# A change to a kernel

A Trainium2 kernel in Tile. Each change is traced through the code before it is run; then its result is given, and at the end why.

## The inputs

From the reference program:

~~~python
D_MODEL = 1024
BATCH = 1
SEQ = 512
DEPTH = 1
N_META = 16
D_MIX = 2 * D_MODEL
D_SSD = D_MIX // 2
SSD_HEAD_DIM = 64
SSD_HEADS = D_SSD // SSD_HEAD_DIM
SSD_GROUPS = 2
SSD_HEADS_PER_GROUP = SSD_HEADS // SSD_GROUPS
SSD_STATE = 128
SSD_CONV = 4
SSD_CHUNK = 256
D_XBC = D_SSD + 2 * SSD_GROUPS * SSD_STATE
D_S5 = D_MIX - D_SSD
S5_GROUP_WIDTH = 16
S5_GROUPS = D_S5 // S5_GROUP_WIDTH
S5_STATE = 64
D_FF = 4 * D_MODEL
D_IN_PROJ = D_SSD + D_XBC + SSD_HEADS + D_S5
NORM_EPS = 1e-5
DT_MIN = 0.001
DT_MAX = 0.1
_first_inputs = first_inputs
_narrow_inputs = first_inputs
DEPTH_2 = 2
CTX_LEN = 256
GRID_W = 64
CONV_DIM = 512
CONV_K = 31
NA_HEADS = 8
HEAD_DIM = 64
NA_DIM = NA_HEADS * HEAD_DIM
NA_KH_MAX = 8
NA_KW = 16
ROPE_THETA = 10000.0
FFN_DIM = 2816
FFN_CONV_K = 3
N_BRANCH = 2
EPS = 1e-6
GLU_END = 2 * CONV_DIM
QKV_END = GLU_END + 3 * NA_DIM
IN_DIM = QKV_END + N_BRANCH * D_MODEL
_drawn_inputs = setup_inputs
def setup_inputs(seed=0):
    out = dict(first_inputs(seed))
    for name, value in second_inputs(seed + 1).items():
        if name != "x":
            out[name + "_2"] = value
    return out
def setup_inputs(seed=0):
    import zlib
    import numpy as np
    out = dict(_drawn_inputs(seed))
    spreads = {}
    factors = {'lam_re': 6.675,
     'ctx_2': 2.748,
     'norm1_g_2': 8.0,
     'conv_dw_b_2': 8.0,
     'conv_ln_g_2': 8.0,
     'conv_ln_b_2': 8.0,
     'na_rpb_2': 8.0,
     'norm2_g_2': 6.392,
     'ffn_dw_b_2': 6.896,
     'final_norm_g_2': 2.837}
    for name, (base, spread) in spreads.items():
        noise = np.random.default_rng([zlib.crc32(name.encode()), seed]).standard_normal(out[name].shape)
        drawn = base * np.exp(spread * noise) if base else spread * noise
        out[name] = jnp.asarray(drawn.astype(out[name].dtype))
    for name, factor in factors.items():
        out[name] = (out[name] * factor).astype(out[name].dtype)
    return out
~~~

## The kernel

This version passes the check below. Parts that the changes do not touch are left out, as marked.

~~~python
from itertools import chain
import numpy as np
import concourse.bacc as bacc
import concourse.bass as bass
import concourse.tile as tile
from concourse import mybir
from concourse.bass_utils import run_bass_kernel_spmd
F32 = mybir.dt.float32
F32R = mybir.dt.float32r
I32 = mybir.dt.int32
AF = mybir.ActivationFunctionType
ALU = mybir.AluOpType
AX = mybir.AxisListType
PSUM = bass.MemoryType.PSUM
DRAM = bass.MemoryType.DRAM
P = 128
META = 16
SEQ = 512
TOK = META + SEQ
HALF = TOK // 2
NCH = TOK // 8
D = 1024
CTX = 256
FFN = 2816
FT = FFN // P
S5U = (0, 2, 4, 6, 1, 3, 5, 7)
CHUNKS = [(0, META)] + [(META + P * i, P) for i in range(4)]
MAGIC = 12582912.0
TWO_PI = 6.283185307179586
def feat(v):
    v = np.asarray(v)
    return np.ascontiguousarray(v.reshape(-1, P).T)
def wpack(w, kt=8, cols=P):
    k, n = w.shape
    return np.ascontiguousarray(
        w.reshape(k // (kt * P), kt, P, n // cols, cols).transpose(0, 3, 2, 1, 4)
    ).reshape(k // (kt * P), n // cols, P, kt * cols)
def wpack_list(w, kts, cols=P):
    out, r = [], 0
    for kt in kts:
        out.append(wpack(w[r * P:(r + kt) * P], kt, cols)[0])
        r += kt
    return out
VEC_FIELDS = [
# ... lines 45 to 51 left out
VEC = {}
# ... lines 53 to 56 left out
NVEC = _o
NVEC1 = VEC["final"][0]
ROWV = {"dt_bias": (0, 16), "a_log": (16, 16), "d_ssd": (32, 16), "log_step": (48, 64),
        "lam_re": (112, 64), "lam_im": (176, 64)}
NROW = 240
CST = {"ident": (0, 128), "tri": (128, 128), "perm": (256, 128), "ones": (384, 128),
       "cidx": (512, 66), "sgn": (578, 1), "kidx": (579, 9)}
NCST = 588
# ... lines 65 to 95 left out
    br, bi, cr, ci = bt(x["b_re"]), bt(x["b_im"]), ct(x["c_re"]), ct(x["c_im"])
# ... lines 97 to 128 left out
BANDS = [0, 8, 24, 32]
KTS = [6, 6, 6, 4]
MTS = [7, 7, 6, 6, 6]
def rope_tables():
    f = np.float32
    inv = f(10000.0) ** (-np.arange(0, 32, 2, dtype=f) / f(32))
    t = np.arange(SEQ)
    ang = [(p.astype(f)[:, None] * inv[None, :]).astype(f) for p in (t // 64, t % 64)]
    cos, sin = np.zeros((P, SEQ), f), np.zeros((P, SEQ), f)
    for p in range(P):
        d = p % 64
        a = ang[d // 32][:, d % 16]
        cos[p] = np.cos(a)
        sin[p] = np.sin(a) * f(-1 if d % 32 < 16 else 1)
    return cos, sin
# ... lines 144 to 157 left out
    return np.stack(out, axis=1)
class Builder:
    AHEAD = 100
    CONV = (600, 300)
    ADALOW, CXCONV = 0, 0
    RAW = 2
    HL = 3
    TABLES = 5
    ADA1 = 12
    PACE = {"ada": 0.55, "mix": 1.1}
    KEEP = 8
    SPLIT = 70
    CV = ((), (0, 1), (2, 3), (), ())
    SC = 0
    UB = (1, 0)
    MB = 0
    GL = (1, 2, 1, 2, 2)
    ORDER = "xPPxSPxSxPSxPxSPSzPSxxPSxzxxSrrzrxdrzrrrre"
    NF = (1, 0)
    SIDE = (1, 2, 2)
    FILL = (2, 2, 2, 2)
    def __init__(self, tc, I, out, tap=None):
        self.tc, self.nc, self.I, self.out = tc, tc.nc, I, out
        self.tapf = tap
        self.count = 0
        self.alt = False
    def tap(self, name, ap):
        if self.tapf:
            self.tapf(self, name, ap)
    def W(self, name, *idx, cols=1024, part=0, tags=None):
# ... lines 188 to 193 left out
        with self.tc.high_priority(offset=self.AHEAD):
            raw = self.wp.tile([P, 1024], F32, tag="raw", name=f"raw{i}", bufs=self.RAW)[:, :cols]
            nc.sync.dma_start(raw, src[:, part * cols:(part + 1) * cols])
        with self.tc.high_priority(offset=self.SPLIT):
            part = lambda k: (
                self.wp.tile([P, 1024], F32R, tag="w" + k, name=f"w{k}{i}", bufs=self.HL)[:, :cols]
# ... lines 200 to 205 left out
    def mm3(self, ps, w, x, first, last):
        mm = self.nc.tensor.matmul
        mm(ps, w[0], x[0], start=first, stop=False)
        mm(ps, w[0], x[1], start=False, stop=False)
        mm(ps, w[1], x[0], start=False, stop=last)
    def gemm(self, w, xs, segs, first=True, last=True, m=P):
        n = len(xs)
        for k in range(n):
            c = slice(k * m, (k + 1) * m)
            for ps, s in segs:
                self.mm3(ps, (w[0][:, c], w[1][:, c]), (xs[k][0][:, s], xs[k][1][:, s]),
                         first and k == 0, last and k == n - 1)
    def a(self, name, dt=F32, cols=TOK, tag="a"):
        if tag == "vp":
            self.alt = not self.alt
            tag = "vb" if self.alt else "p"
        size, bufs = self.tags[tag]
        if tag in ("b4", "s2"):
            return getattr(self, tag)(name, cols)
        return self.ap.tile([P, size], dt, tag=tag, name=name, bufs=bufs)[:, :cols]
    def b4(self, name, cols=1152):
        return self.bp.tile([P, 1152], F32, tag="b4", name=name, bufs=self.B4)[:, :cols]
    def s2(self, name, cols=TOK, dt=F32):
        return self.bp.tile([P, 576], dt, tag="s2", name=name, bufs=self.S2)[:, :cols]
    def gps(self, name):
        return self.gp.tile([P, 512], F32, tag="g", name=name)
    def bank(self, name, i):
        return (self.mps if self.UB[i] else self.gps)(name)
    def mps(self, name):
        return self.mp.tile([P, 512], F32, tag="m", name=name)
    def small(self, name, cols, dt=F32):
        return self.sp.tile([P, self.SM], dt, tag="sm", name=name)[:, :cols]
    def split(self, name, src, scale=None, cols=SEQ, tag="a"):
        nc = self.nc
        if self.tags.get(tag, (SEQ,))[0] >= 2 * cols and cols <= SEQ // 2:
            both = self.a(name, F32R, 2 * cols, tag)
            hi, lo = both[:, :cols], both[:, cols:]
        else:
            hi = self.a(name + "h", F32R, cols, tag)
            lo = self.a(name + "l", F32R, cols, tag)
        if scale is None:
            nc.scalar.copy(hi, src)
            nc.vector.tensor_sub(lo, src, hi.bitcast(F32))
        else:
            nc.scalar.activation(hi, src, AF.Copy, scale=scale)
            nc.vector.scalar_tensor_tensor(lo, src, scale, hi.bitcast(F32),
                                           op0=ALU.mult, op1=ALU.subtract)
        return hi, lo
    def rsqrt(self, name, src, scale, eps):
        V = self.nc.vector
# ... lines 256 to 261 left out
        V.tensor_scalar(t, v.bitcast(I32), 1, None, op0=ALU.logical_shift_right)
# ... lines 263 to 269 left out
    def run(self, steps, fill=lambda: None):
        while True:
            try:
                next(steps)
            except StopIteration as e:
                return e.value
            fill()
    def sumsq(self, *args, **kw):
        self.run(self.sumsq_steps(*args, **kw))
    def sumsq_steps(self, name, xs, n, ps, tag, slices=None, base=0, square=True, scale=None,
# ... lines 280 to 283 left out
        K = len(xs)
# ... lines 285 to 310 left out
        ps, o, base = None, 0, 0
# ... lines 312 to 324 left out
    def C(self, name):
        o, n = CST[name]
        return self.cst[:, o:o + n]
    def vec(self, name, i, n=1):
        o, _ = VEC[name]
        if o < NVEC1:
            return self.vect[:, o + i:o + i + n]
        return self.vect2[:, o - NVEC1 + i:o - NVEC1 + i + n]
    def row(self, name):
        o, n = ROWV[name]
        return self.rowv[:, o:o + n]
    def exp_acc(self, name, x, n):
        V = self.nc.vector
# ... lines 338 to 343 left out
        V.tensor_scalar(k, xc, 1.4426950408889634, MAGIC, op0=ALU.mult, op1=ALU.add)
        V.tensor_scalar(k, k, MAGIC, None, op0=ALU.subtract)
# ... lines 346 to 350 left out
        V.tensor_scalar(ki, k, 127.0, None, op0=ALU.add)
        V.tensor_scalar(ki, ki, 23, None, op0=ALU.logical_shift_left)
        V.scalar_tensor_tensor(p, p, 1.0, ki.bitcast(F32), op0=ALU.add, op1=ALU.mult)
        return p
    def setup(self):
        nc = self.nc
        self.cst = self.kp.tile([P, NCST], F32, name="cst")
        self.vect = self.kp.tile([P, NVEC1], F32, name="vect")
        self.rowv = self.bp.tile([P, NROW], F32, name="rowv")
        self.hT = [self.kp.tile([P, TOK], F32, name=f"hT{k}") for k in range(8)]
# ... lines 361 to 364 left out
        self.vect2 = self.kp.tile([P, NVEC - NVEC1], F32, name="vect2")
# ... lines 366 to 368 left out
    def in_proj(self):
        nc = self.nc
        V, A, T = nc.vector, nc.scalar, nc.tensor
        xs = []
        pss = self.mps("ss1")
# ... lines 374 to 378 left out
        rs = self.bp.tile([P, 8], F32, name="rs1k")
        A.copy(rs[:, :5], y)
        self.rs1 = rs
        rsb = self.bp.tile([P, TOK], F32, name="rsb1")
# ... lines 383 to 385 left out
        self.uD = [self.dp.tile([P, TOK], F32, name=f"uD{m}") for m in range(8)]
        self.yD = [self.dp.tile([P, SEQ], F32, name=f"yD{m}") for m in range(8)]
# ... lines 388 to 403 left out
    def dt_proj(self):
        nc = self.nc
        V, A, T = nc.vector, nc.scalar, nc.tensor
        hs = [slice(0, HALF), slice(HALF, TOK)]
        w = self.W("w_dt", 0, cols=128)
        ps = [self.gps(f"dt_{i}") for i in range(2)]
# ... lines 410 to 424 left out
        A.activation(e, e, AF.Exp, scale=-1.0)
        V.tensor_scalar(z, e, 2.0, None, op0=ALU.add)
# ... lines 427 to 432 left out
        V.scalar_tensor_tensor(q, q, 1.0, z, op0=ALU.add, op1=ALU.mult)
        dt = self.bp.tile([P, 80], F32, name="dt")
        V.tensor_scalar(dt, v, 0.0, None, op0=ALU.max)
        V.scalar_tensor_tensor(dt, q, 2.0, dt, op0=ALU.mult, op1=ALU.add)
        self.dt = dt
    def dt_scan(self):
        nc = self.nc
        V, A, T = nc.vector, nc.scalar, nc.tensor
# ... lines 441 to 443 left out
        dta = self.bp.tile([P, 80], F32, name="dta")
# ... lines 445 to 452 left out
        acs = self.bp.tile([P, 160], F32, name="acs")
        A.copy(acs, pa[:, :160])
        ex = self.bp.tile([P, 240], F32, name="acsx")
# ... lines 456 to 458 left out
        dte = self.bp.tile([P, 80], F32, name="dte")
# ... lines 460 to 465 left out
        self.aD = self.dp.tile([64, P], F32, name="aD")
# ... lines 467 to 470 left out
    def xbc_proj(self, f):
        nc = self.nc
        V, A = nc.vector, nc.scalar
        hs = [slice(0, HALF), slice(HALF, TOK)]
        w = self.W("w_xbc", f)
        ps = [self.gps(f"xbc{f}_{i}") for i in range(2)]
        self.gemm(w, self.xs, [(ps[i][:, :HALF], hs[i]) for i in range(2)])
        xr = self.bp.tile([P, TOK + 3], F32, tag="xr", name=f"xr{f}", bufs=2)
# ... lines 479 to 517 left out
    def ssd_chunk(self, i):
        nc = self.nc
        V, A, T = nc.vector, nc.scalar, nc.tensor
        o, n = CHUNKS[i]
        ident = self.C("ident")
# ... lines 523 to 603 left out
    def ssd_out(self):
        T = self.nc.tensor
# ... lines 606 to 616 left out
    def s5_tables(self):
        nc = self.nc
        V, A = nc.vector, nc.scalar
# ... lines 620 to 628 left out
        V.tensor_scalar(n, n, MAGIC, None, op0=ALU.subtract)
# ... lines 630 to 645 left out
        self.r8 = self.bp.tile([P, 64], F32, name="r8")
        self.mag8 = self.bp.tile([P, 64], F32, name="mag8")
# ... lines 648 to 690 left out
    def sincos(self, f, t, sn, cs):
        V, A = self.nc.vector, self.nc.scalar
        V.tensor_scalar(t, f, MAGIC, MAGIC, op0=ALU.add, op1=ALU.subtract)
        V.tensor_sub(f, f, t)
        A.activation(cs, f, AF.Sin, scale=TWO_PI / 2)
        A.activation(sn, f, AF.Sin, scale=TWO_PI)
        A.activation(cs, cs, AF.Square)
        V.tensor_scalar(cs, cs, -2.0, 1.0, op0=ALU.mult, op1=ALU.add)
    def s5_prepare(self, m):
        nc = self.nc
        V, A, T = nc.vector, nc.scalar, nc.tensor
# ... lines 702 to 706 left out
        X = self.b4(f"X{m}", 1024)
# ... lines 708 to 724 left out
        Y = self.b4(f"Y{m}")
# ... lines 726 to 748 left out
        V.tensor_tensor(d3, d3, self.C("ident")[:16, :16].unsqueeze(1).to_broadcast([16, 8, 16]),
                        op=ALU.mult)
        V.tensor_add(Kt[:16, :, 0:16], Kt[:16, :, 0:16], d3)
        M = self.M5[m % len(self.M5)]
# ... lines 753 to 756 left out
    def s5_scan(self, m, mats):
        nc = self.nc
        V, A, T = nc.vector, nc.scalar, nc.tensor
        gs = slice(8 * m, 8 * m + 8)
        Pm, Yg, M = mats
# ... lines 762 to 767 left out
        U = self.hT[S5U[m]]
        S, R = self.s2(f"S{m}"), t
        hf = [slice(0, HALF), slice(HALF, TOK)]
        for q in range(2):
            ps = self.mps(f"S{m}_{q}")
            for r in range(4):
                g = 4 * q + r
                T.matmul(ps[:, r * NCH:(r + 1) * NCH], Pm[:, g * P:(g + 1) * P],
                         U[:, g * NCH:(g + 1) * NCH], start=True, stop=True)
            A.copy(S[:, hf[q]], ps[:, :HALF])
            pp = self.mps(f"Sp{m}_{q}")
            T.matmul(pp[:, :HALF], self.C("perm"), S[:, hf[q]], start=True, stop=True)
            V.tensor_mul(f[:, hf[q]], pp[:, :HALF], sn[:, hf[q]])
            V.tensor_mul(R[:, hf[q]], S[:, hf[q]], cs[:, hf[q]])
        V.tensor_add(R, R, f)
        m8 = f
        A.copy(v3(m8), self.mag8[:, gs].unsqueeze(2).to_broadcast([P, 8, NCH]))
        nc.gpsimd.memset(v3(m8)[:, :, 0:1], 0.0)
        Z = S
        V.tensor_tensor_scan(Z, m8, R, 0.0, op0=ALU.mult, op1=ALU.add)
        for q in range(2):
            pp = self.mps(f"Zp{m}_{q}")
            T.matmul(pp[:, :HALF], self.C("perm"), Z[:, hf[q]], start=True, stop=True)
            V.tensor_mul(f[:, hf[q]], pp[:, :HALF], sn[:, hf[q]])
            V.tensor_mul(R[:, hf[q]], Z[:, hf[q]], cs[:, hf[q]])
        V.tensor_sub(R, R, f)
        py = self.mps(f"y5{m}")
        for g in range(8):
            T.matmul(py[:, g * 64:(g + 1) * 64], M[:, g, :], U[:, g * NCH + 2:(g + 1) * NCH],
# ... lines 797 to 799 left out
        ye = self.s2(f"ye{m}", 512)
        A.copy(ye, py)
        nc.sync.dma_start(self.yD[m], ye)
    def s5_result(self, m):
        nc = self.nc
        V, A = nc.vector, nc.scalar
# ... lines 806 to 811 left out
        yv = yt.rearrange("p (t c) -> p c t", t=8)
        A.copy(tc8(hi), yv)
        V.tensor_sub(tc8(lo), yv, tc8(hi.bitcast(F32)))
        self.y5.append((hi, lo))
        self.tap(f"y5g{m}", hi.bitcast(F32))
    def glu(self):
        nc = self.nc
        V, A = nc.vector, nc.scalar
        al = slice(0, SEQ)
        v = []
        hb = self.bp.tile([P, 16], F32, name="hb")
        V.tensor_scalar(hb, self.vec("b_glu", 0, 16), 0.5, None, op0=ALU.mult)
        for i in range(8):
            pg = self.gps(f"glug{i}")
            self.gemm(self.W("w_glu", 8 + i), self.y5, [(pg, al)])
            s = self.s2(f"gs{i}", 512)
            A.activation(s, pg, AF.Tanh, scale=0.5, bias=hb[:, 8 + i:9 + i])
            pa = self.gps(f"glua{i}")
            self.gemm(self.W("w_glu", i), self.y5, [(pa, al)])
            vt = self.s2(f"v5{i}", SEQ)
            A.activation(vt, pa, AF.Identity, scale=0.5, bias=hb[:, i:i + 1])
            V.scalar_tensor_tensor(vt, s, 1.0, vt, op0=ALU.add, op1=ALU.mult)
            v.append(vt)
            yield
        pss = self.mps("ssv")
        self.sumsq("sv", v, SEQ, pss, "f")
        rs = self.rsqrt("rsv", pss[:, :4], 1.0 / D, 1e-5)
        self.rsv = self.bcast("rsbv", [(rs[:, i:i + 1], P) for i in range(4)],
                              self.s2("rsvb", SEQ))
# ... lines 841 to 844 left out
    def out_proj(self, half, mix, side):
        V = self.nc.vector
# ... lines 847 to 858 left out
    def mlp(self):
        nc = self.nc
        V, A = nc.vector, nc.scalar
        al = slice(0, SEQ)
        h = [t[:, META:] for t in self.hT]
        xs = [self.split(f"hg{k}", h[k], self.vec("g_mlp", k), tag="h") for k in range(8)]
        pss = self.mps("ssm")
        self.sumsq("sm", h, SEQ, pss, "t", apart=True)
        rs = self.rsqrt("rsm", pss[:, :4], 1.0 / D, 1e-5)
        rsb = self.bcast("rsbm", [(rs[:, i:i + 1], P) for i in range(4)],
                         self.a("rsbm", F32, SEQ, "t"))
        j = 0
        for c, kt in enumerate(MTS):
            hid = []
            for f in range(kt):
                ps = (self.mps if self.MB else self.gps)(f"up{c}_{f}")
                self.gemm(self.W("w_up", j), xs, [(ps, al)])
                j += 1
                r = self.a(f"r{c}_{f}", F32, SEQ, "t")
                V.scalar_tensor_tensor(r, ps, 0.0, rsb, op0=ALU.max, op1=ALU.mult)
                A.activation(r, r, AF.Square)
                hid.append(self.split(f"hd{c}_{f}", r, tag="gt"))
# ... lines 881 to 886 left out
    def ada(self, l, rtag, wtag, jtag, tiles):
        nc = self.nc
        V, A = nc.vector, nc.scalar
        kinds = ("lat", "ctx")
        if (l, "lat") not in self.mod:
            for kind in kinds:
                self.mod[l, kind] = self.kp.tile([P, 48], F32, name=f"mod{l}{kind}")
        H = D // 2
        rows = {}
        for i, kind in enumerate(kinds):
            rows[kind] = []
            for h in range(2):
                r = self.a(f"sc{l}{tiles[0]}{kind}{h}", F32, H, rtag)
                nc.sync.dma_start(r, self.I["cond"][i:i + 1, h * H:(h + 1) * H].to_broadcast([P, H]))
                s = self.a(f"sj{l}{tiles[0]}{kind}{h}", F32, H, jtag)
                A.activation(s, r, AF.Tanh, scale=0.5)
                V.scalar_tensor_tensor(r, s, 1.0, r, op0=ALU.add, op1=ALU.mult)
                rows[kind].append(r)
        for t in tiles:
            live = [k for k in kinds if k == "lat" or l == 0 or t < 16]
            part = self.small(f"ap{l}{t}", 2)
            for h in range(2):
                with self.tc.high_priority(offset=self.AHEAD):
# ... lines 910 to 918 left out
    def ada_end(self, l):
        V = self.nc.vector
# ... lines 921 to 932 left out
    def rms_bcast(self, *args, fill=lambda: None, **kw):
        fill()
        steps = self.rms_steps(*args, **kw)
        next(steps)
        return self.run(steps, fill)
    def rms_steps(self, name, xs, n, eps, dim=D, tag="t", dst=None, apart=False):
        pss = self.mps(name + "ss")
        nt = n // P
        yield from self.sumsq_steps(name, xs, n, pss, tag, apart=apart)
        yield
        rs = self.rsqrt(name + "r", pss[:, :nt], 1.0 / dim, eps)
        return self.bcast(name + "b", [(rs[:, i:i + 1], P) for i in range(nt)], dst)
    def modulated(self, name, l, kind, which, xs, n, rsb, tag, tmp="t", scale=None, out=None):
        V, A = self.nc.vector, self.nc.scalar
# ... lines 947 to 949 left out
        for k in range(8):
            t = self.a(f"{name}t{k}", F32, n, tmp)
            V.tensor_mul(t, xs[k], rsb)
            A.activation(t, t, AF.Identity,
                         scale=(mod[:, sc:sc + 8] if scale is None else scale)[:, k:k + 1],
                         bias=mod[:, sh + k:sh + k + 1])
            if out is None:
                res.append(self.split(f"{name}x{k}", t, cols=n, tag=tag))
# ... lines 958 to 960 left out
    def modnorm(self, name, l, kind, which, xs, sl, tag="h", tmp="t", fill=lambda: None, out=None):
        n = sl.stop - sl.start
        xs = [x[:, sl] for x in xs]
        rsb = self.rms_bcast(name, xs, n, 1e-6, tag=tmp, fill=fill)
        fill()
        return self.modulated(name, l, kind, which, xs, n, rsb, tag, tmp,
                              out=out and [[c[:, sl] for c in o] for o in out])
    def value_proj(self, nm, l, h, nt, dst):
        for c in range(2):
            ps = [self.gps(f"{nm}v{c}_{i}") for i in range((nt + 1) // 2)]
            for kb in range(2):
                w = self.W(f"p_v{l}", kb, c)
                for i in range(nt):
                    pt = ps[i // 2][:, (i % 2) * 256:(i % 2 + 1) * 256]
                    for k in range(4):
                        x = h[kb * 4 + k]
                        wk = (w[0][:, k * 256:(k + 1) * 256], w[1][:, k * 256:(k + 1) * 256])
                        self.mm3(pt, (x[0][:, i * P:(i + 1) * P], x[1][:, i * P:(i + 1) * P]), wk,
                                 kb == 0 and k == 0 and i % 2 == 0, kb == 1 and k == 3 and i % 2 == 1)
            for i in range(nt):
                self.nc.scalar.copy(dst[i][:, c * 256:(c + 1) * 256],
                                    ps[i // 2][:, (i % 2) * 256:(i % 2 + 1) * 256])
    def ctx_kv(self, l, h):
        nm = f"kv{l}"
        for hp in range(4):
            pk = self.gps(f"{nm}k{hp}")
            self.gemm(self.W(f"p_in{l}", 12 + hp), h, [(pk[:, :CTX], slice(0, CTX))])
            self.split_to(self.kc[hp], pk[:, :CTX])
            if hp % 2:
                yield
        self.value_proj(nm, l, h, 2, self.vc)
    def split_to(self, dst, src):
        self.nc.scalar.copy(dst[0], src)
        self.nc.vector.tensor_sub(dst[1], src, dst[0].bitcast(F32))
    def conv_in(self, nm, l, i, h, n, tag="t", utag="u"):
        V, A, G = self.nc.vector, self.nc.scalar, self.nc.gpsimd
# ... lines 997 to 1008 left out
    def conv(self, nm, l, i, u, n, tag):
        V, A = self.nc.vector, self.nc.scalar
        ac = self.a(f"{nm}cv{i}", F32, n, tag)
        A.activation(ac, u[:, 0:n], AF.Identity, scale=self.vec(f"cdw{l}", i),
                     bias=self.vec(f"cdwb{l}", i))
        for k in range(1, 31):
            V.scalar_tensor_tensor(ac, u[:, k:k + n], self.vec(f"cdw{l}", 4 * k + i), ac,
                                   op0=ALU.mult, op1=ALU.add)
        return ac
    def conv_stats(self, nm, acc, n, tmp, rtag):
        V = self.nc.vector
        nt = n // P
        pss = self.mps(nm + "mu")
        yield from self.sumsq_steps(nm + "mu", acc, n, pss, tmp, square=False)
        yield
        mu = self.small(nm + "muc", nt)
        V.tensor_scalar(mu, pss[:, :nt], 1.0 / 512, None, op0=ALU.mult)
        mub = self.bcast(nm + "mub", [(mu[:, i:i + 1], P) for i in range(nt)])
        for k in range(4):
            V.tensor_sub(acc[k], acc[k], mub)
        return (yield from self.rms_steps(nm + "ln", acc, n, 1e-6, 512, tmp,
                                          self.a(nm + "lnr", F32, n, rtag)))
    def conv_norm(self, nm, l, acc, rsb, n, tag, tmp):
        nc = self.nc
        V, A = nc.vector, nc.scalar
        out = []
        for k in range(4):
            t = self.a(f"{nm}cs{k}", F32, n, tmp)
            V.tensor_mul(t, acc[k], rsb)
            th = self.a(f"{nm}ct{k}", F32, n, tmp)
            ends = {"scale": self.vec(f"lng{l}", k), "bias": self.vec(f"lnb{l}", k)}
            A.activation(th, t, AF.Tanh, **ends)
            A.activation(t, t, AF.Identity, **ends)
            V.scalar_tensor_tensor(t, th, 1.0, t, op0=ALU.add, op1=ALU.mult)
            if n < SEQ:
                out.append(self.split(f"{nm}cs{k}", t, cols=n, tag=tag))
            else:
                out.append((self.a(f"{nm}cs{k}h", F32R, n, tag),
                            self.a(f"{nm}cs{k}l", F32R, n, "qk")))
                self.split_to(out[-1], t)
            self.tap(f"cs{nm}{k}", out[-1][0].bitcast(F32))
        return out
    def softmax_pair(self, nm, qs, ks, vs, y, bias=None):
        nc = self.nc
        V, A, T = nc.vector, nc.scalar, nc.tensor
        nk = len(vs)
        n = nk * P
        hs = [slice(64 * hh, 64 * hh + 64) for hh in range(2)]
        pss = [self.mps(f"{nm}s{hh}") for hh in range(2)]
        for a, b in ((0, 0), (0, 1), (1, 0)):
            for hh in range(2):
                k = ks[b](hs[hh])
                out = pss[hh][:, :n]
                if len(k.shape) == 3:
                    out = out.rearrange("p (a b) -> p a b", a=2)
                T.matmul(out, qs[a][hs[hh]], k, start=(a + b == 0), stop=(a == 1))
        ws = []
        for hh in range(2):
            ps = pss[hh]
            mx, sm = self.small(f"{nm}mx{hh}", 1), self.small(f"{nm}sm{hh}", 1)
            if bias is None:
                V.reduce_max(mx, ps[:, :n], axis=AX.X)
            else:
                m0 = self.small(f"{nm}m0{hh}", 1)
                V.reduce_max(m0, ps[:, 256:], axis=AX.X)
                V.tensor_tensor_reduce(ps[:, :256], ps[:, :256], bias[hh], 1.0, m0,
                                       ALU.add, ALU.max, mx)
            V.tensor_scalar(mx, mx, -1.0, None, op0=ALU.mult)
            w = self.a(f"{nm}p{hh}", F32, n, "p")
            A.activation(w, ps[:, :n], AF.Exp, bias=mx, accum_out=sm)
            V.reciprocal(sm, sm)
            V.tensor_scalar(w, w, sm, None, op0=ALU.mult)
            for q in range(nk):
                T.transpose(ps[:, q * P:(q + 1) * P], w[:, q * P:(q + 1) * P], self.C("ident"))
            A.copy(w, ps[:, :n])
            ws.append(w)
        po = pss[0][:, :P]
        for q in range(nk):
            for hh in range(2):
                T.matmul(po[hs[hh]], vs[q][:, hs[hh]], ws[hh][:, q * P:(q + 1) * P],
                         start=(q == 0), stop=(q == nk - 1))
        y(po)
    def ctx_mix(self):
        nc = self.nc
        V, A, T = nc.vector, nc.scalar, nc.tensor
        l, nm, n = 0, "cx", CTX
        al = slice(0, n)
        xs = []
        for k in range(4):
            t = self.a(f"xc{k}", F32, 2 * n, "cv")
            xs += [t[:, :n], t[:, n:]]
        for k in range(8):
# ... lines 1101 to 1112 left out
        for hp in range(4):
            pk = self.gps(f"{nm}k{hp}")
            self.gemm(self.W(f"p_in{l}", 12 + hp), h, [(pk[:, :n], al)])
            self.split_to(self.kc[hp], pk[:, :n])
            pq = self.gps(f"{nm}q{hp}")
            self.gemm(self.W(f"p_in{l}", 8 + hp), h, [(pq[:, :n], al)])
            t = self.a(f"{nm}qt{hp}", F32, n, "b")
            A.activation(t, pq[:, :n], AF.Copy, scale=0.125)
            qq = self.split(f"{nm}q{hp}", t, cols=n, tag="vb")
            yield
            yf = self.a(f"{nm}yf{hp}", F32, n, "b")
            for qt in range(2):
                o = slice(qt * P, (qt + 1) * P)
                self.softmax_pair(
                    f"{nm}{hp}_{qt}", [x[:, o] for x in qq],
                    [lambda s, x=x: x[s, :] for x in self.kc[hp]],
                    [v[:, hp * P:(hp + 1) * P] for v in self.vc],
                    lambda po: A.copy(yf[:, o], po))
                yield
            ys.append(self.split(f"{nm}y{hp}", yf, cols=n, tag="yf"))
        with self.tc.high_priority(offset=-self.CXCONV):
            acc = [self.conv(nm, l, i, us[i], n, "cv") for i in range(4)]
        yield
        rsb = yield from self.conv_stats(nm, acc, n, "b", "u")
        cs = self.conv_norm(nm, l, acc, rsb, n, "cv", "b")
        yield
        ms = []
        for f in range(8):
            sg = self.gates(nm, l, f, h, n, "b")
# ... lines 1142 to 1155 left out
    def gates(self, nm, l, f, h, n, tag, which=(0, 1)):
        out = []
        for b in which:
            pg = self.gps(f"{nm}g{f}_{b}")
            self.gemm(self.W(f"p_in{l}", 20 + 8 * b + f), h, [(pg[:, :n], slice(0, n))])
            s = self.a(f"{nm}gs{f}_{b}", F32, n, tag)
            self.nc.scalar.activation(s, pg[:, :n], AF.Tanh, scale=0.5)
            out.append(s)
        return out
    def merge_half(self, nm, l, f, b, sg, src, n):
        V = self.nc.vector
        w = self.W(f"p_cn{l}", b, f, cols=512)
        pb = self.gps(f"{nm}b{f}_{b}")
        self.gemm(w, src, [(pb[:, :n], slice(0, n))])
        V.scalar_tensor_tensor(sg[b], sg[b], 1.0, pb[:, :n], op0=ALU.add, op1=ALU.mult)
    def merge_end(self, nm, l, f, sg, n, tag):
        self.nc.vector.tensor_add(sg[0], sg[0], sg[1])
        m = self.split(f"{nm}m{f}", sg[0], cols=n, tag=tag)
        self.tap(f"m{nm}{f}", m[0].bitcast(F32))
        return m
    def mix_out(self, nm, l, f, kind, xs, ms, sl, ws=None):
        ws = ws or [self.W(f"p_out{l}", f)]
        ps, x = self.gps(f"{nm}o{f}_{sl.start}")[:, sl], xs[f][:, sl]
        k = 8 // len(ws)
        for i, w in enumerate(ws):
            self.gemm(w, ms[i * k:(i + 1) * k], [(ps, sl)], i == 0, i == len(ws) - 1)
        self.nc.vector.scalar_tensor_tensor(x, ps, self.mod[l, kind][:, 16 + f:17 + f],
                                            x, op0=ALU.mult, op1=ALU.add)
        self.tap(f"xm{nm}{f}", xs[f])
    def lat_mix(self, l, h, after=lambda: None):
        nc = self.nc
        V, A, T = nc.vector, nc.scalar, nc.tensor
        nm, n = f"lat{l}", SEQ
# ... lines 1189 to 1191 left out
        vD = self.dp.tile([SEQ, 512], F32, name=f"vD{l}")
# ... lines 1193 to 1198 left out
        def convs(step):
            for i in self.CV[step]:
                u = self.conv_in(nm, l, i, h, n)
                with self.tc.high_priority(offset=-self.CONV[i // 2]):
                    acc.append(self.conv(nm, l, i, u, n, "cv"))
        convs(0)
        for hp in range(4):
# ... lines 1206 to 1211 left out
            for t, c in zip(kk, self.kc[hp]):
                A.copy(t[:, SEQ:], c.bitcast(F32))
            pq = self.gps(f"{nm}q{hp}")
            self.gemm(self.W(f"p_in{l}", 8 + hp), h, [(pq, al)])
# ... lines 1216 to 1228 left out
            vb = []
            for j in range(2):
                b = self.a(f"{nm}vb{hp}_{j}", F32, 512, "vb")
                for ct in range(4):
                    o = BANDS[ct] * 8 + j * P
                    nc.sync.dma_start(b[:, ct * P:(ct + 1) * P], vD[o:o + P, hp * P:(hp + 1) * P])
                vb.append(b)
            yf = self.a(f"{nm}yf{hp}", F32, n, "yf")
            bias = {}
            for qt in range(4):
                bi = min(qt, 1) if qt < 3 else 2
                for _ in range(self.FILL[qt] if hp == 3 else 0):
                    fill.pop(0)()
                for hh in range(2):
                    if (hh, bi) not in bias:
                        bias[hh, bi] = self.a(f"{nm}bi{2 * hp + hh}{bi}", F32, 256, "b")
                        nc.sync.dma_start(bias[hh, bi], self.I[f"rpb{l}"][2 * hp + hh, bi])
                o = slice(qt * P, (qt + 1) * P)
                self.softmax_pair(
                    f"{nm}{hp}_{qt}", [x[:, o] for x in qq],
                    [lambda s, x=x: self.two_runs(x[s, :], BANDS[qt] * 8, SEQ, 256) for x in kk],
                    [b[:, o] for b in vb] + [v[:, hp * P:(hp + 1) * P] for v in self.vc],
                    lambda po: A.copy(yf.rearrange("p (r t c) -> p t r c", r=8, t=4)[:, qt],
                                      po.rearrange("p (r c) -> p r c", c=16)),
                    [bias[hh, bi] for hh in range(2)])
            yfs.append(yf)
            convs(hp + 1)
        for step in fill:
            step()
        ys = [(self.a(f"{nm}y{hp}h", F32R, n, "vb"), self.a(f"{nm}y{hp}l", F32R, n, "qk"))
              for hp in range(4)]
        for hp in range(4):
            self.split_to(ys[hp], yfs[hp])
        ms = []
# ... lines 1263 to 1266 left out
    def two_runs(self, x, at, to, n):
        v = x[:, at:at + n]
        return bass.AP(v.tensor, v.offset, (v.ap[0], (to - at, 2), (1, n)))
    def rope(self, name, ps, scale, dst):
        V, A = self.nc.vector, self.nc.scalar
        x, sw = self.a(name + "x", F32, SEQ, "t"), self.a(name + "s", F32, SEQ, "t")
        if scale is None:
            A.copy(x, ps)
        else:
            A.activation(x, ps, AF.Copy, scale=scale)
        V.stream_shuffle(sw, x, mask=[(i + 16) % 32 for i in range(32)])
# ... lines 1278 to 1280 left out
        if scale is None:
            p = lambda t: t.rearrange("p (c r) -> p r c", r=8)
            i = x.rearrange("p (r c) -> p r c", r=8)
            V.tensor_add(x, x, sw)
            A.copy(p(hi), i)
            V.tensor_sub(p(lo), i, p(hi.bitcast(F32)))
        else:
# ... lines 1288 to 1290 left out
            for t in range(4):
                A.copy(o(hi)[:, t], i[:, t])
                V.tensor_sub(o(lo)[:, t], i[:, t], o(hi.bitcast(F32))[:, t])
    def ffn(self, l, segs, ends, after, side=None, before=None):
        nc = self.nc
        V, A = nc.vector, nc.scalar
        hs = [s[4] for s in segs]
        ws, us, open_ = {}, {}, {}
        def up(i, j, b, half=False):
            kind, xs, n, tags = segs[i][:4]
            t, nm = FT * b + j, f"{kind}{l}f"
            if t not in ws:
                ws[t] = self.W(f"p_up{l}", t)
            wv = lambda k: self.vec(f"fdw{l}", 2 * FT * k + t)
            if half:
                open_[t] = self.bank(f"{nm}u{t}", i)
                sl = slice(0, n // 2)
                self.gemm(ws[t], hs[i], [(open_[t][:, sl], sl)], last=False)
                return
            ps = open_.get(t)
            if ps is None:
                ps = self.bank(f"{nm}u{t}", i)
                self.gemm(ws[t], hs[i], [(ps[:, :n], slice(0, n))])
            else:
                sl = slice(n // 2, n)
                self.gemm(ws[t], hs[i], [(ps[:, sl], sl)], first=False)
            u = self.a(f"{nm}c{t}", F32, n, tags["t"])
            A.activation(u, ps[:, :n], AF.Identity, scale=wv(1), bias=self.vec(f"fdwb{l}", t))
            V.scalar_tensor_tensor(u[:, 1:], ps[:, :n - 1], wv(0), u[:, 1:],
                                   op0=ALU.mult, op1=ALU.add)
# ... lines 1321 to 1335 left out
        for c, kt in enumerate(KTS):
# ... lines 1337 to 1349 left out
            def down(f, parts, w=None):
                w = w or self.W(f"p_dn{l}_{c}", f, cols=kt * P)
                for i, sl in parts:
                    kind, xs, n, _ = segs[i]
                    x = xs[f][:, sl]
                    ps = self.gps(f"{kind}{l}d{c}_{f}_{sl.start}")[:, sl]
                    self.gemm(w, hid[i], [(ps, sl)])
                    V.scalar_tensor_tensor(x, ps, self.mod[l, kind][:, 40 + f:41 + f],
                                           x, op0=ALU.mult, op1=ALU.add)
# ... lines 1359 to 1363 left out
            else:
                ws = [side is None and f >= self.NF[l] and self.W(
                    f"p_dn{l}_{c}", f, cols=kt * P, tags={"hi": "qk", "lo": ("vb", "yf")[f // 4]})
                    for f in range(8)]
                for f in range(8):
                    down(f, ends[:2 if f < self.NF[l] else 1], ws[f])
                rest = (down(f, [ends[1]], ws[f]) for f in range(self.NF[l], 8))
                after(lambda: next(rest, None))
                for _ in rest:
                    pass
            j0 += kt
    def first_norms(self, x, fill):
        V, A = self.nc.vector, self.nc.scalar
        ps, ps2 = self.mps("fin1"), self.mps("fin1g")
        fill()
        self.sumsq("fin1", x, SEQ, ps, "t")
        self.sumsq("fin1g", x, SEQ, ps2, "t", scale="g_final")
        fill()
        fill()
        g = self.small("fin1c", 8)
        V.tensor_mul(g, self.mod[0, "lat"][:, 8:16], self.vec("g_final", 0, 8))
        rs = self.rsqrt("fin1r", ps[:, :4], 1.0 / D, 1e-5)
        v = self.small("fin1v", 4)
        V.tensor_mul(v, ps2[:, :4], rs)
        V.tensor_mul(v, v, rs)
# ... lines 1389 to 1393 left out
        rsb = self.bcast("fin1b", [(rs[:, i:i + 1], P) for i in range(4)],
                         self.a("fin1b", F32, SEQ, "yf"))
        def scale():
            for k in range(8):
                V.scalar_tensor_tensor(x[k], x[k], self.vec("g_final", k), rsb,
                                       op0=ALU.mult, op1=ALU.mult)
                self.tap(f"x1{k}", x[k])
        return h, scale
    def last_norm(self, x, sl, fill=lambda: None):
        V, A = self.nc.vector, self.nc.scalar
        n = sl.stop - sl.start
        rsb = self.rms_bcast(f"fin2{sl.start}", [t[:, sl] for t in x], n, 1e-6, fill=fill, apart=True)
        fill()
        for k in range(0, 8, 2):
            t = self.a(f"fin2o{k}{sl.start}", F32, 2 * n, "t").rearrange("p (k n) -> p k n", k=2)
            for i in range(2):
                V.scalar_tensor_tensor(t[:, i], x[k + i][:, sl], self.vec("final", k + i), rsb,
                                       op0=ALU.mult, op1=ALU.mult)
            self.nc.sync.dma_start(self.out[k:k + 2, :, sl].rearrange("k p n -> p k n"), t)
    def setup2(self):
        nc = self.nc
        self.cos = self.cxp.tile([P, SEQ], F32, name="cos")
        self.sin = self.cxp.tile([P, SEQ], F32, name="sin")
# ... lines 1417 to 1422 left out
        self.kc = [[self.cxp.tile([P, CTX], F32R, name=f"kc{hp}{c}") for c in "hl"]
                   for hp in range(4)]
        self.vc = [self.cxp.tile([P, 512], F32, name=f"vc{i}") for i in range(2)]
        self.xcD = self.dp.tile([8, P, CTX], F32, name="xcD")
    def ctx_stream(self):
        nc = self.nc
        for _ in self.ada(0, "yf", "cv", "t", range(self.ADA1, 40)):
            yield "ada"
        self.ada_end(0)
        for last in self.ctx_mix():
            yield last or "mix"
    def second_block(self, side):
# ... lines 1435 to 1449 left out
        for f in range(8):
            self.mix_out("lat0", 0, f, "lat", x, ms, al)
        side = chain(self.ada(0, "yf", "u", "t", range(40, 48)),
                     self.ada(1, "yf", "u", "t", range(48)))
        lat, ctx = {"h": "h", "t": "t", "hid": "gt"}, {"h": "qk", "t": "b", "hid": "vp"}
        kv = []
        def ctx_end(fill):
            for _ in side:
                pass
            self.ada_end(1)
            kv.append(self.ctx_kv(1, self.modnorm(
                "c1", 1, "ctx", 1, xc, slice(0, CTX), "qk", "b", fill)))
# ... lines 1462 to 1466 left out
        ms = self.lat_mix(1, h)
        ws = []
        for f in range(8):
            ws.append(None if f < 2 else [self.W(
                "p_out1", f, cols=512, part=i, tags={"hi": t, "lo": u}) for i, (t, u) in enumerate(
                    ((("qk", "vb"), ("qk", "vb")) if f < 4 else
                     (("qk", "yf"), ("qk", "yf")) if f < 6 else (("p", "p"), ("cv", "cv"))))])
            self.mix_out("lat1", 1, f, "lat", x, ms, al if f < 2 else fst, ws[f])
        rest = (self.mix_out("lat1", 1, f, "lat", x, ms, snd, ws[f]) for f in range(2, 8))
        h = [[self.a(f"lat1fx{k}{c}", F32R, SEQ, "h") for c in "hl"] for k in range(8)]
        self.modnorm("lat1fa", 1, "lat", 2, x, fst, fill=lambda: next(rest, None), out=h)
# ... lines 1478 to 1483 left out
    def build(self, upto="all"):
        tc = self.tc
        from contextlib import ExitStack
        with ExitStack() as st:
            self.kp = st.enter_context(tc.tile_pool(name="kp", bufs=1))
            self.wp = st.enter_context(tc.tile_pool(name="wp", bufs=3))
            self.dp = st.enter_context(tc.tile_pool(name="dp", bufs=1, space=DRAM))
# ... lines 1491 to 1494 left out
            with tc.tile_pool(name="gp", bufs=4, space=PSUM) as self.gp, \
                    tc.tile_pool(name="sp", bufs=12) as self.sp, \
                    tc.tile_pool(name="mp", bufs=4, space=PSUM) as self.mp, \
                    tc.tile_pool(name="ap", bufs=1) as self.ap, \
                    tc.tile_pool(name="bp", bufs=1) as self.bp:
# ... lines 1500 to 1540 left out
            self.cxp = st.enter_context(tc.tile_pool(name="cxp", bufs=1))
# ... lines 1542 to 1545 left out
            with tc.tile_pool(name="gp2", bufs=3, space=PSUM) as self.gp, \
                    tc.tile_pool(name="sp2", bufs=16) as self.sp, \
                    tc.tile_pool(name="mp2", bufs=5, space=PSUM) as self.mp, \
                    tc.tile_pool(name="ap2", bufs=1) as self.ap:
# ... lines 1550 to 1559 left out
def kernel(**inputs):
    nc = bacc.Bacc("TRN2", target_bir_lowering=False, num_devices=1)
    arrays = pack_inputs(inputs)
    ins = {k: nc.dram_tensor(f"in_{k}", v.shape, F32, kind="ExternalInput").ap()
           for k, v in arrays.items()}
    out = nc.dram_tensor("out_x", (8, P, SEQ), F32, kind="ExternalOutput").ap()
    with tile.TileContext(nc) as tc:
        Builder(tc, ins, out).build()
    r = run_bass_kernel_spmd(nc, [{f"in_{k}": v for k, v in arrays.items()}], core_ids=[0])
    got = r.results[0]["out_x"]
    return np.ascontiguousarray(got.reshape(D, SEQ).T)[None]
~~~

## The check

Each version is built for the chip and then run in the instruction-level simulator with its race detector on. The run must end, and the outputs must be finite and agree with the reference within bounds. A version can fail by a data race, a semaphore race, a deadlock, NaN or inf, wrong values, a read of memory that it has not written, or a refusal by the build. The simulator fills memory that was never written with NaN and refuses most reads of bytes that still belong to an earlier tile. Tile gives a tile its slot at its first write; tiles of one tag take their slots in the order in which the code first writes them, while other ready work may be reordered; a deadlock over slots is found when the kernel is built.

## Change 1, to the kernel above

~~~diff
--- before.py
+++ after.py
@@ -1062,32 +1062,34 @@
                 if len(k.shape) == 3:
                     out = out.rearrange("p (a b) -> p a b", a=2)
                 T.matmul(out, qs[a][hs[hh]], k, start=(a + b == 0), stop=(a == 1))
-        ws = []
+        mx, sm = self.small(f"{nm}mx", 2), self.small(f"{nm}sm", 2)
         for hh in range(2):
-            ps = pss[hh]
-            mx, sm = self.small(f"{nm}mx{hh}", 1), self.small(f"{nm}sm{hh}", 1)
+            ps, m = pss[hh], mx[:, hh:hh + 1]
             if bias is None:
-                V.reduce_max(mx, ps[:, :n], axis=AX.X)
+                V.reduce_max(m, ps[:, :n], axis=AX.X)
             else:
                 m0 = self.small(f"{nm}m0{hh}", 1)
                 V.reduce_max(m0, ps[:, 256:], axis=AX.X)
                 V.tensor_tensor_reduce(ps[:, :256], ps[:, :256], bias[hh], 1.0, m0,
-                                       ALU.add, ALU.max, mx)
-            V.tensor_scalar(mx, mx, -1.0, None, op0=ALU.mult)
+                                       ALU.add, ALU.max, m)
+        V.tensor_scalar(mx, mx, -1.0, None, op0=ALU.mult)
+        ws = []
+        for hh in range(2):
+            ps = pss[hh]
             w = self.a(f"{nm}p{hh}", F32, n, "p")
-            A.activation(w, ps[:, :n], AF.Exp, bias=mx, accum_out=sm)
-            V.reciprocal(sm, sm)
-            V.tensor_scalar(w, w, sm, None, op0=ALU.mult)
+            A.activation(w, ps[:, :n], AF.Exp, bias=mx[:, hh:hh + 1], accum_out=sm[:, hh:hh + 1])
             for q in range(nk):
                 T.transpose(ps[:, q * P:(q + 1) * P], w[:, q * P:(q + 1) * P], self.C("ident"))
             A.copy(w, ps[:, :n])
             ws.append(w)
-        po = pss[0][:, :P]
+        V.reciprocal(sm, sm)
+        po, pr = pss[0][:, :P], pss[1][:, :P]
+        T.transpose(pr, sm.unsqueeze(2).to_broadcast([P, 2, 64]), self.C("ident"))
         for q in range(nk):
             for hh in range(2):
                 T.matmul(po[hs[hh]], vs[q][:, hs[hh]], ws[hh][:, q * P:(q + 1) * P],
                          start=(q == 0), stop=(q == nk - 1))
-        y(po)
+        y(po, pr)
     def ctx_mix(self):
         nc = self.nc
         V, A, T = nc.vector, nc.scalar, nc.tensor
@@ -1127,7 +1129,7 @@
                     f"{nm}{hp}_{qt}", [x[:, o] for x in qq],
                     [lambda s, x=x: x[s, :] for x in self.kc[hp]],
                     [v[:, hp * P:(hp + 1) * P] for v in self.vc],
-                    lambda po: A.copy(yf[:, o], po))
+                    lambda po, pr: V.tensor_tensor(yf[:, o], po, pr, op=ALU.mult))
                 yield
             ys.append(self.split(f"{nm}y{hp}", yf, cols=n, tag="yf"))
         with self.tc.high_priority(offset=-self.CXCONV):
@@ -1248,8 +1250,10 @@
                     f"{nm}{hp}_{qt}", [x[:, o] for x in qq],
                     [lambda s, x=x: self.two_runs(x[s, :], BANDS[qt] * 8, SEQ, 256) for x in kk],
                     [b[:, o] for b in vb] + [v[:, hp * P:(hp + 1) * P] for v in self.vc],
-                    lambda po: A.copy(yf.rearrange("p (r t c) -> p t r c", r=8, t=4)[:, qt],
-                                      po.rearrange("p (r c) -> p r c", c=16)),
+                    lambda po, pr: V.tensor_tensor(
+                        yf.rearrange("p (r t c) -> p t r c", r=8, t=4)[:, qt],
+                        po.rearrange("p (r c) -> p r c", c=16),
+                        pr.rearrange("p (r c) -> p r c", c=16), op=ALU.mult),
                     [bias[hh, bi] for hh in range(2)])
             yfs.append(yf)
             convs(hp + 1)
~~~

### Trace

1. The hunks in order.
 - `softmax_pair`, first part: `mx` and `sm` become one two-column tile each, tag `"sm"`, shared by both heads. Head `hh` uses column `hh`. The negation covers both columns at once and moves between two loops.
 - `softmax_pair`, second part: the two lines that normalised `w` go. One `V.reciprocal(sm, sm)` follows both heads. `pr = pss[1][:, :P]` is new, filled by a transpose of `sm` broadcast to `[P, 2, 64]`.
 - `y(po, pr)` takes two arguments.
 - `ctx_mix`: the callback becomes `V.tensor_tensor(yf[:, o], po, pr, op=ALU.mult)`.
 - `lat_mix`: the callback becomes a `V.tensor_tensor` over rearranged views of `yf`, `po` and `pr`.

2. Do the `small` tiles hold the new shapes? `self.small(f"{nm}mx", 2)` slices `[P, self.SM]` to 2 columns. `first_norms` asks for 8 columns from the same helper, so 2 fits. In the `ctx_mix` path the tag sees `mx` and then `sm`. In the `lat_mix` path the first writes are `m0` of head 0, `mx`, `m0` of head 1, `sm`. That is four tiles per call where there were six. The pools hold `bufs=12` and `bufs=16`, so all four can live together and no slot cycle arises from this tag.

3. Is every column of `mx` written before the joint negation? With `bias is None`, trips hh=0 and hh=1 each run `V.reduce_max(m, ps[:, :n], axis=AX.X)`, filling columns 0 and 1. With a bias, `tensor_tensor_reduce(..., m)` fills the same column, seeded by `m0`, which the line above it wrote. `V.tensor_scalar(mx, mx, -1.0, ...)` then reads two written columns. These are Vector instructions reading what earlier Vector instructions wrote. The Trainium skill, under "VectorE: DVE Perf Modes", says that needs a semaphore, and Tile emits it from the tracked access to the same tile. Closed by that dependency.

4. Is `sm` complete? The Exp of hh=0 writes `accum_out=sm[:, 0:1]` and that of hh=1 writes `sm[:, 1:2]`. Both precede `V.reciprocal(sm, sm)` in the code, and the reciprocal reads the same tile, so Tile orders it. Each row sum contains exp(0)=1 at the maximum, so no reciprocal is infinite. The unnormalised `w` lies in 0 to 1 and each sum is at most n: 256 in `ctx_mix`, 512 in `lat_mix`. No overflow follows.

5. Do the banks hold up? `pss[0]` and `pss[1]` are two `m` tiles of 512 fp32 columns, one bank each. The transposes of `w` write up to `ps[:, :n]`, and `A.copy(w, ps[:, :n])` empties them. Only then does `pr` overwrite columns 0:128 of `pss[1]`, while `po` overwrites the same columns of `pss[0]`. The write-after-read is on tracked tiles, so Scalar must have read before the array writes. `pr` and `po` are in different banks, so the `start` flags of the `po` group cannot touch `pr`. Within `po`, head 0 covers partitions 0-63 and head 1 covers 64-127, which are disjoint quadrants.

6. Is the transposed broadcast the right factor? `sm.unsqueeze(2).to_broadcast([P, 2, 64])` has element (query, hh, d) = 1/sum of head hh for that query. Flattened, it has 128 columns, and its transpose gives `pr[64*hh+d, query]`. `po[hs[hh]]` comes from `vs[q][:, hs[hh]]` as the stationary operand, so its partition is 64*hh+d and its free index is the query within the tile. The indices agree for d=0, 31, 63 in both heads. Partitions come from dim 0 alone and the zero step is in the free dims. Whether the transpose builder accepts a three-dimensional input against a two-dimensional output is not shown; the free counts are 2*64=128 and agree with the identity. This stays a small open question.

7. Do the callback shapes match? In `ctx_mix` it is `[128,128]` three times. In `lat_mix`, `yf` is viewed as (r=8, t=4, c=16) and slice `qt` gives `[P, 8, 16]`. Both `po` and `pr`, rearranged with c=16, give `[P, 8, 16]`. The shapes are equal for qt=0, 1 and 3. The lambdas are called inside `softmax_pair`, before `qt` or `o` moves on, so late binding does no harm.

8. Are the operands of the callback legal? Before, `A.copy(yf[:, o], po)` read one PSUM tensor. Now `V.tensor_tensor` takes `po`, which is `pss[0][:, :P]`, and `pr`, which is `pss[1][:, :P]`. Both come from `self.mps`, whose pool is created with `space=PSUM`. The Trainium skill, under "PSUM — Partial Sum Buffer", states that a VectorE instruction may take at most one tensor input from PSUM; given two, the chip reads the second as zeros and reports nothing. The exemption for pointer scalars does not apply: `pr` is a full `[P, 128]` stream. The other exemption, the match-value pairs, does not apply either. No printed line copies `pr` to SBUF first.

9. Does anything printed elsewhere set a precedent for two PSUM streams? `V.tensor_mul(f[:, hf[q]], pp[:, :HALF], sn[:, hf[q]])` has one. `merge_half` pairs `pb` with the SBUF tile `sg[b]`. `tensor_tensor_reduce` pairs `ps` with `bias[hh]`, which a DMA filled. `V.tensor_mul(v, ps2[:, :4], rs)` has one. The printed Vector lines each keep to one, so step 8's instruction is new in kind. It is unconditional: the first `softmax_pair` call in `ctx_mix` already emits it.

10. How does the operand fault show? A builder that checks operands against the hardware rule refuses the kernel before anything runs. Without such a check, a simulator that follows the chip would multiply by zero and `yf` would become all zeros: finite but wrong. One that ignores the limit would give the correct product, by steps 4 to 7. Which of these holds is not shown in the code.

11. Weighing. Tile sizes, bank use, ordering and index algebra all close. The certain fault is the double PSUM read in both callbacks, a broken hardware rule present on every schedule. It would be met first at the build; wrong values are the second candidate. The forecast is that the build refuses the kernel over the two PSUM inputs of `V.tensor_tensor`.

Verdict before the run: the build refuses it (chance of passing: 11 in 100).

### Result

The version was refused by the build.

~~~text
AssertionError: matmul: the stationary operand (lhsT) lowers to [[16, 128], [1, 2], [0, 64]], which must be a [K, M] pattern with exactly one free dimension (got 3 dims including the partition dim); slice or rearrange lhsT so its free dims merge (the compiler back end: "RHS AP can only have one free dimension")
  line 1559, in build: step = next(side)
  line 1436, in ctx_stream: for last in self.ctx_mix():
  line 1128, in ctx_mix: self.softmax_pair(
  line 1087, in softmax_pair: T.transpose(pr, sm.unsqueeze(2).to_broadcast([P, 2, 64]), self.C("ident"))
~~~

## Trying a fix

The message refuses the new T.transpose in softmax_pair, first reached from ctx_mix. Its input becomes the stationary operand: [16, 128] is the partition step and count, [1, 2] the two columns of sm, [0, 64] the added broadcast. The steps 1 and 0 cannot merge, so two free dimensions remain where one is allowed. Step 6 left this open. A repair must give each stationary read one free dimension: one transpose per head, of one column broadcast to 64, into partitions hs[hh] of pr. Step 8's fault stands behind it: both callbacks read po and pr from PSUM. Copying pr into ws[0][:, :P] after the last matmul has read it mends both callbacks at one place and needs no new tile.

~~~diff
--- before.py
+++ after.py
@@ -1085,10 +1085,12 @@
         V.reciprocal(sm, sm)
         po, pr = pss[0][:, :P], pss[1][:, :P]
-        T.transpose(pr, sm.unsqueeze(2).to_broadcast([P, 2, 64]), self.C("ident"))
+        for hh in range(2):
+            T.transpose(pr[hs[hh]], sm[:, hh:hh + 1].to_broadcast([P, 64]), self.C("ident"))
         for q in range(nk):
             for hh in range(2):
                 T.matmul(po[hs[hh]], vs[q][:, hs[hh]], ws[hh][:, q * P:(q + 1) * P],
                          start=(q == 0), stop=(q == nk - 1))
-        y(po, pr)
+        A.copy(ws[0][:, :P], pr)
+        y(po, ws[0][:, :P])
     def ctx_mix(self):
         nc = self.nc
~~~

Each stationary pattern becomes 128 partitions by one zero-step run of 64, and the two outputs fill pr on disjoint quadrants. The callbacks then read po from PSUM and the factor from SBUF. The copy into ws[0] must wait for the value matmul that reads ws[0][:, :P], which Tile tracks; no slot is added, though that one lives until the callback. The remaining risk is a builder that dislikes a zero-step stationary operand or a 64-partition transpose output. A pass is likely. Chance of passing: 86 in 100.

The patched version was refused by the build.

~~~text
DOES NOT COMPILE: (Matmult: I-7527)Source Kernel "kernel:"File "kernel.py",line 1088 [INTERNAL_ERROR] [NCC_IBIR151] PSUM partition on transpose matrix multiplication outputs must be 0, got partition 64 instead!
[cut]
~~~

### A second try, on top of the first

The first fault is gone: the one-column broadcast is no longer refused. The first try's patch fell short in its own new line. The message names line 1088 and a transpose output that starts at partition 64 instead of 0. In the loop over hh, head 0 writes pr[0:64], but head 1 writes pr[hs[1]], which starts at 64*1 = 64. A plain matmul has no such limit here: the po loop already writes po[hs[hh]] at partition 64. With the broadcast column as stationary operand and ident as moving operand, its sum over queries k of sm[k, hh] * ident[k, q] leaves sm[q, hh] in all 64 rows of the head. So T.matmul, with start and stop set, supplies the same factor.

~~~diff
--- before.py
+++ after.py
@@ -1086,5 +1086,6 @@
         po, pr = pss[0][:, :P], pss[1][:, :P]
         for hh in range(2):
-            T.transpose(pr[hs[hh]], sm[:, hh:hh + 1].to_broadcast([P, 64]), self.C("ident"))
+            T.matmul(pr[hs[hh]], sm[:, hh:hh + 1].to_broadcast([P, 64]), self.C("ident"),
+                     start=True, stop=True)
         for q in range(nk):
             for hh in range(2):
~~~

The operands keep their accepted shapes: 128 by 64 stationary, 128 by 128 moving, 64 by 128 out. Each start clears only its own head's two quadrants of pss[1], and po lies in the other bank. The reciprocals are finite, so the zeros of ident add nothing. What remains is whether later stages accept the zero-step stationary operand, and whether another refusal was hidden behind this one; both look unlikely. Chance of passing: 88 in 100.

The patched version passed the check.

The run confirms the two patches together: the one-column stationary operand builds, and values agree with the reference; nothing was run on a chip. The patch cures the fault and keeps deferred normalisation. It adds one ScalarE copy per call, which waits for the value matmul that reads `ws[0][:, :P]` and holds `ws[0]` until the callback. No run tested that copy alone, so its need for this check is not proven. The printed code shows no other place to mend.

## Why change 1 failed

By the first message, a stationary operand may have exactly one free dimension. Two of count above 1 merge only when the outer step equals inner step times inner count: here 0*64 = 0 against 1. By the second, a float32 transpose like this one must write PSUM from partition 0; change 1 kept that rule, since `pr` starts at partition 0, and only the first try broke it. The lines before the change kept both: each transpose read `w[:, q * P:(q + 1) * P]`, 128 adjacent columns, and normalising needed no transpose.

On a chip. The build refuses this version, so no program exists and nothing reaches a chip.

The trace in hindsight. The outcome was reached by a wrong cause. Step 8 decided it, on the two PSUM inputs of `V.tensor_tensor`. Step 6 held the refused line and left it: "This stays a small open question". It counted 2*64=128 and noted the zero step, but never set that step against the outer step of 1; the result settles that doubt.

Step 11 is false in "It would be met first at the build" and in its forecast of a refusal "over the two PSUM inputs of `V.tensor_tensor`": `T.transpose(pr, ...)` runs before `y(po, pr)` in the same call, so the build stopped before the callback.

The double PSUM read is a real fault by the PSUM page of the Trainium skill, but whether this build refuses it was not run. The patched version lacks it: `A.copy(ws[0][:, :P], pr)` moves the factor to SBUF, and each callback then reads one PSUM tensor.

To carry over. When a change passes a broadcast or rearranged view to a matmul or transpose, write out the stationary operand's step and count pairs and check that its free dimensions merge into one; a matching element count does not show it.
